# A change to a kernel

A Trainium2 kernel in Tile. Each change is traced through the code before it is run; then its result is given, and at the end why.

## The inputs

From the reference program:

~~~python
D_MODEL = 2048
BATCH = 1
SEQ = 256
DEPTH = 1
GRID_W = 64
CTX_LEN = 256
N_MIXERS = 4
ALPHA = (2.0 * DEPTH) ** 0.25
BETA = (8.0 * DEPTH) ** -0.25
Q_BLOCK = 128
ROPE_THETA = 10000.0
LN_EPS = 1e-6
RMS_EPS = 1e-6
N_MOD = 6
HEAD_DIM = 128
GQA_HEADS = D_MODEL // HEAD_DIM
GQA_KV_HEADS = GQA_HEADS // 4
GQA_GROUP = GQA_HEADS // GQA_KV_HEADS
GQA_QKV = (GQA_HEADS + 2 * GQA_KV_HEADS) * HEAD_DIM
DIFF_HEADS = D_MODEL // (2 * HEAD_DIM)
POOL_WINDOWS = (2, 4, 8, 16)
POOL_GROUP = D_MODEL // len(POOL_WINDOWS)
N_GROUPS = 4
EXPERTS_PER_GROUP = 4
N_EXPERTS = N_GROUPS * EXPERTS_PER_GROUP
TOP_K = 2
EXPERT_FF = 3 * D_MODEL // 8
kernel_name = "hybrid_interleaved_diffusion_trunk"
_drawn_inputs = setup_inputs
def setup_inputs(seed: int = 0) -> dict:
    key = jax.random.key(seed)
    ks = iter(jax.random.split(key, 32))
    d, L = D_MODEL, DEPTH
    nA, nB, nC, nD = _n_uses(0), _n_uses(1), _n_uses(2), _n_uses(3)
    def nrm(shape, std):
        return jax.random.normal(next(ks), shape, jnp.float32) * std
    return {
        'x': nrm((BATCH, SEQ, d), 1.0),
        'c': nrm((BATCH, d), 1.0),
        'ctx': nrm((BATCH, CTX_LEN, d), 1.0),
        'c_ctx': nrm((d,), 1.0),
        'mod_w': nrm((L, d, N_MOD * d), 0.5 * d ** -0.5),
        'mod_b': nrm((L, N_MOD * d), 0.02),
        'ln_g': 1.0 + nrm((L, 2, d), 0.05),
        'ln_b': nrm((L, 2, d), 0.02),
        'rt_grp_w': nrm((L, d, N_GROUPS), d ** -0.5),
        'rt_grp_b': nrm((L, N_GROUPS), 0.01),
        'rt_exp_w': nrm((L, d, N_EXPERTS), d ** -0.5),
        'rt_exp_b': nrm((L, N_EXPERTS), 0.01),
        'ex_w_gate': nrm((L, N_EXPERTS, d, EXPERT_FF), d ** -0.5),
        'ex_w_up': nrm((L, N_EXPERTS, d, EXPERT_FF), d ** -0.5),
        'ex_w_down': nrm((L, N_EXPERTS, EXPERT_FF, d), BETA * EXPERT_FF ** -0.5),
        'conv_in_w': nrm((nA, d, 3 * d), d ** -0.5),
        'conv_w': nrm((nA, 3, d), 3 ** -0.5),
        'conv_out_w': nrm((nA, d, d), BETA * d ** -0.5),
        'pool_w': nrm((nB, len(POOL_WINDOWS), POOL_GROUP, POOL_GROUP), BETA * POOL_GROUP ** -0.5),
        'pool_scale': 1.0 + nrm((nB, d), 0.1),
        'gqa_qkv_w': nrm((nC, d, GQA_QKV), d ** -0.5),
        'gqa_qk_norm': 1.0 + nrm((nC, 2, HEAD_DIM), 0.05),
        'gqa_out_w': nrm((nC, GQA_HEADS * HEAD_DIM, d), BETA * d ** -0.5),
        'diff_qkv_w': nrm((nD, d, 3 * d), d ** -0.5),
        'diff_lambda': nrm((nD, 4, HEAD_DIM), 0.1),
        'diff_subln': 1.0 + nrm((nD, 2 * HEAD_DIM), 0.05),
        'diff_out_w': nrm((nD, d, d), BETA * d ** -0.5),
    }
def setup_inputs(seed=0):
    import zlib
    import numpy as np
    out = dict(_drawn_inputs(seed))
    spreads = {}
    factors = {'mod_b': 3.306, 'rt_grp_b': 64.0, 'rt_exp_b': 46.954}
    for name, (base, spread) in spreads.items():
        noise = np.random.default_rng([zlib.crc32(name.encode()), seed]).standard_normal(out[name].shape)
        drawn = base * np.exp(spread * noise) if base else spread * noise
        out[name] = __import__('jax').numpy.asarray(drawn.astype(out[name].dtype))
    for name, factor in factors.items():
        out[name] = (out[name] * factor).astype(out[name].dtype)
    return out
~~~

## The kernel

This version passes the check below. Parts that the changes do not touch are left out, as marked.

~~~python
import os
from contextlib import ExitStack
import concourse.bass as bass
import concourse.tile as tile
from concourse import mybir
from concourse.masks import make_identity
from concourse._compat import with_exitstack
F32 = mybir.dt.float32
F32R = mybir.dt.float32r
BF16 = mybir.dt.bfloat16
I32 = mybir.dt.int32
AF = mybir.ActivationFunctionType
ALU = mybir.AluOpType
AX = mybir.AxisListType
ET = mybir.EngineType
PSUM = bass.MemoryType.PSUM
P = 128
D = 2048
KT = D // P
T = 256
FF = 768
NE = 16
ALPHA = 2.0 ** 0.25
EPS = 1e-6
BIG = 1.0e30
RING = 6
ACC_GROUPS = 4
YB = 4
DRIP = (1, 6, 3)
EXTRA = [0, 0, 2, 4, 6]
KGS = [2, 2, 4, 4, 4]
BEFORE = 2
EARLY = 3
AT = 1
QS = {2: ((0, 0), (2, 1), (1, 0), (3, 1)), 3: ((0, 1), (1, 1), (2, 0), (3, 1)), 4: ((0, 1), (1, 1), (2, 1), (3, 1))}
CG = 8
CAPS = [32, 128, 128, 128, 64, 64, 64] + [32] * 9
SEQ = [0, 15, 14, 1, 13, 12, 2, 11, 10, 3, 9, 4, 8, 5, 6, 7]
GROUPS = [[0], [15, 14, 13, 12], [1], [2], [11, 10, 9, 8], [3], [4, 5], [6, 7]]
PREPARE = {14: 2, 13: 3, 12: 4, 11: 5, 9: 6, 8: 7}
XG = [1, 0, 0, 0, 0, 0, 1, 0]
OVER_K = 2
NOV = NE * OVER_K
KSET = (1, 3)
PIECES = [(0, 512), (512, 512), (1024, 512), (1536, 256), (1792, 256)]
def packs():
    out = []
    for cap in (32, 64):
        rs, k = [r for r in SEQ if CAPS[r] == cap], P // cap
        out += [(rs[i : i + k] + [None] * k)[:k] for i in range(0, len(rs), k)]
    return out
@with_exitstack
def trunk_kernel(
    ctx: ExitStack,
    tc: tile.TileContext,
    x: bass.AP,
    c: bass.AP,
    mod_w: bass.AP,
    mod_b: bass.AP,
    ln_g: bass.AP,
    ln_b: bass.AP,
    rt_grp_w: bass.AP,
    rt_grp_b: bass.AP,
    rt_exp_w: bass.AP,
    rt_exp_b: bass.AP,
    ex_w_gate: bass.AP,
    ex_w_up: bass.AP,
    ex_w_down: bass.AP,
    conv_in_w: bass.AP,
    conv_w: bass.AP,
    conv_out_w: bass.AP,
    out: bass.AP,
):
    nc = tc.nc
    V, S, G, TE = nc.vector, nc.scalar, nc.gpsimd, nc.tensor
    const = ctx.enter_context(tc.tile_pool(name="const", bufs=1))
    ring = ctx.enter_context(tc.tile_pool(name="ring", bufs=RING))
    psum = ctx.enter_context(tc.tile_pool(name="psum", bufs=2, space=PSUM))
    p1_ctx = tc.tile_pool(name="p1", bufs=1)
    p1 = p1_ctx.__enter__()
    def mm_tile(name):
        return psum.tile([P, 512], F32, tag="mm", bufs=6, name=name)
    def aux_tile(name):
        return psum.tile([P, 512], F32, tag="aux", bufs=2, name=name)
    loads = []
    tiles = {}
    state, tenant = {"issued": 0, "ring": 0}, {}
    wide = {}
    def place(name, half, shape, dt=F32):
        return const.tile(shape, dt, tag=f"place{half}", name=name)
    def add_load(fn):
        loads.append(fn)
        return len(loads) - 1
    def get(i):
        while state["issued"] < min(len(loads), i + RING + 2):
            n = state["issued"]
            j = (n - wide["from"]) % (RING + 2)
            slot = j if wide["from"] <= n < wide["to"] and j < 2 else 2 + state["ring"] % RING
            if tenant.get(slot, wide["free"] if slot < 2 else -1) >= i:
                break
            tenant[slot] = n
            if slot < 2:
                w = place(f"w{n}", slot, [P, 2 * D])[:, :3072]
            else:
                w = ring.tile([P, 3072], F32, tag="w", name=f"w{n}")
                state["ring"] += 1
            loads[n](w)
            tiles[n] = w
            state["issued"] += 1
        return tiles[i]
    def rows(ap):
        return ap.rearrange("(t p) c -> p t c", p=P)
    mod_w0 = mod_w[0]
    cin = conv_in_w[0].rearrange("(t p) (a c) -> p a t c", p=P, a=3)
    cout = conv_out_w[0]
    def expert_loads(e, pieces=None):
        gu, dn = [], []
        one = (lambda src: src[0][e : e + 1]) if isinstance(e, int) else (lambda src: src[0][bass.ds(e, 1)])
        for q in range(4):
            for src in (ex_w_gate, ex_w_up):
                def fn(w, src=src, q=q):
                    s = one(src)[:, q * 512 : (q + 1) * 512, :]
                    nc.sync.dma_start(w, s.rearrange("o (p j) f -> p (o j f)", j=4))
                gu.append(add_load(fn))
        if pieces is None:
            for i in range(4):
                def fn(w, hf=i // 2, c0=i % 2 * 3072):
                    s = one(ex_w_down)[:, hf * 384 : hf * 384 + 384, :]
                    nc.sync.dma_start(w, s.rearrange("o (p j) f -> p (o j f)", j=3)[:, c0 : c0 + 3072])
                dn.append(add_load(fn))
            return gu, dn
        for c0, n in pieces:
            def fn(w, c0=c0, n=n):
                for hf in range(2):
                    s = one(ex_w_down)[:, hf * 384 : hf * 384 + 384, c0 : c0 + n]
                    nc.sync.dma_start(
                        w[:, hf * 3 * n : (hf + 1) * 3 * n].rearrange("p (j c) -> p j c", c=n),
                        s.rearrange("o (p j) f -> p (o j) f", j=3)
                    )
            dn.append((add_load(fn), c0, n))
        return gu, dn
    T1 = const.tile([P, P], F32, name="T1")
    T2 = const.tile([P, P], F32, name="T2")
    S.dma_start(T1[96:112, :], c.rearrange("o (t p) -> (o t) p", p=P))
    S.dma_start(T1[0:96, :], mod_b.rearrange("o (t p) -> (o t) p", p=P))
    S.dma_start(T2[0:32, :], ln_g[0].rearrange("a (t p) -> (a t) p", p=P))
    S.dma_start(T2[32:64, :], ln_b[0].rearrange("a (t p) -> (a t) p", p=P))
    S.dma_start(T2[64:112, :], conv_w[0].rearrange("a (t p) -> (a t) p", p=P))
    ident = const.tile([P, P], F32, name="ident")
    make_identity(nc, ident)
    selG = const.tile([P, 1], F32, name="selG")
    V.memset(selG, 0.0)
    for g in range(4):
        V.memset(selG[32 * g : 32 * g + 1, :], 1.0)
    onesF = p1.tile([P, 1], F32, name="onesF")
    V.memset(onesF, 1.0)
    def pad(n):
        const.tile([P, n], F32, name=f"pad{n}")
    xt = const.tile([P, 2, D], F32, name="xt")
    for h in range(2):
        S.dma_start(xt[:, h, :], x[0, h * P : (h + 1) * P, :])
    pt = aux_tile("pt1")
    TE.transpose(pt[:, :112], T1[:112, :], ident[:112, :112])
    T1t = p1.tile([P, 112], F32, name="T1t")
    V.tensor_copy(T1t[:, :], pt[:, :112])
    modbT = T1t[:, :96]
    sT = const.tile([P, KT], F32, name="sT")
    S.activation(sT[:, :], T1t[:, 96:112], AF.Silu)
    pt = aux_tile("pt2")
    TE.transpose(pt[:, :112], T2[:112, :], ident[:112, :112])
    T2t = const.tile([P, 112], F32, name="T2t")
    V.tensor_copy(T2t[:, :], pt[:, :112])
    m5, m5_sums = {}, []
    G4 = const.tile([P, KT], F32, name="G4")
    B3 = const.tile([P, KT], F32, name="B3")
    GB = const.tile([P, 2, KT], F32, name="GB")
    rsum = const.tile([P, 20], F32, name="rsum")
    lrow = const.tile([P, T], F32, name="lrow")
    modT = p1.tile([P, 6, KT], F32, name="modT")
    eps = const.tile([P, 1], F32, name="eps")
    V.memset(eps, EPS)
    def row_bcast(ps, src, n, r0):
        for i in range(4):
            TE.matmul(ps[:, i * P : (i + 1) * P], ident[:n, r0 + i : r0 + i + 1].to_broadcast([n, P]), src[:n, :],
                      start=True, stop=True)
    pending, queue = [], []
    def mod_load(m, c0, n, t0, nt):
        def load(w):
            nc.sync.dma_start(
                w[:, : nt * n].rearrange("p (t c) -> p t c", c=n),
                rows(mod_w0[t0 * P : (t0 + nt) * P, m * D + c0 : m * D + c0 + n]),
            )
        return load
    def gemv_cols(m, c0, n, on_vector=False):
        box = {}
        nb, k0 = n // P, c0 // P
        def late():
            pt = aux_tile(f"gc{m}_{c0}")
            for i in range(nb):
                TE.transpose(pt[:, i * P : (i + 1) * P], box["r"][:, i * P : (i + 1) * P], ident)
            sm = const.tile([P, 4], F32, tag="gsum", bufs=2, name=f"gs{m}_{c0}")
            V.tensor_reduce(out=sm[:, :nb], in_=pt[:, :n].rearrange("p (i c) -> p i c", i=nb)[:, :, :: 1 if on_vector else 32],
                            axis=AX.X, op=ALU.add)
            V.scalar_tensor_tensor(
                out=modT[:, m, k0 : k0 + nb], in0=sm[:, :nb], scalar=1.0 if m in (1, 4) else 0.0,
                in1=modbT[:, m * KT + k0 : m * KT + k0 + nb], op0=ALU.add, op1=ALU.add)
        per = min(KT, 3072 // n)
        for t0 in range(0, KT, per):
            nt = min(per, KT - t0)
            def work(w, t0=t0, nt=nt):
                if t0 == 0 and not on_vector:
                    box["ps"] = aux_tile(f"gv{m}_{c0}")
                for k in range(nt):
# ... lines 214 to 218 left out
                    elif kt == 0:
                        def fn(ws=ws):
                            box["r"] = p1.tile([P, 512], F32, tag="rows", bufs=2, name=f"rows{m}{c0}")
                            S.mul(box["r"][:, :n], ws, sT[:, 0:1])
                        queue.append(fn)
                    else:
                        def fn(ws=ws, kt=kt):
                            V.scalar_tensor_tensor(out=box["r"][:, :n], in0=ws, scalar=sT[:, kt : kt + 1],
                                                   in1=box["r"][:, :n], op0=ALU.mult, op1=ALU.add)
                            if kt == KT - 1:
                                pending.append(late)
                        queue.append(fn)
                if t0 + nt == KT and not on_vector:
                    box["r"] = p1.tile([P, 512], F32, tag="rows", bufs=2, name=f"rows{m}{c0}")
                    S.copy(box["r"][:, :n], box["ps"][:, :n])
                    pending.append(late)
            yield mod_load(m, c0, n, t0, nt), work
    def gemv_rows(m, q, dst, tile_fn, done):
# ... lines 237 to 252 left out
    def gemv_vector(q, dst):
        def finish():
            o = slice(32 * q, 32 * q + 32)
            V.tensor_tensor(out=dst[o], in0=dst[o], in1=bias_rows[2][o], op=ALU.add)
            ps = aux_tile(f"gb2{q}")
            TE.matmul(ps[:, :], onesF.to_broadcast([P, P]), dst, start=True, stop=True)
            S.copy(dst, ps[:, :])
        for t0, nt in ((0, 6), (6, 6), (12, 4)):
            def work(w, t0=t0, nt=nt):
                for k in range(nt):
                    def fn(ws=w[:, k * 512 : (k + 1) * 512], kt=t0 + k):
                        if kt == 0:
                            S.mul(dst, ws, sT[:, 0:1])
                            return
                        V.scalar_tensor_tensor(out=dst, in0=ws, scalar=sT[:, kt : kt + 1], in1=dst, op0=ALU.mult, op1=ALU.add)
                        if kt == KT - 1:
                            pending.append(finish)
                    queue.append(fn)
            yield mod_load(2, q * 512, 512, t0, nt), work
    def finish_rows(m, q, dst):
        ps = aux_tile(f"gb{m}{q}")
        TE.matmul(ps[:, :], selG.to_broadcast([P, P]), dst, start=True, stop=True)
        S.copy(dst, ps[:, :])
    bias_rows = {}
    for m, pool in ((2, p1), (5, const)):
        bias_rows[m] = pool.tile([P, 512], F32, name=f"bias{m}")
        G.memset(bias_rows[m], 0.0)
        S.dma_start(bias_rows[m][0:128:32, :], mod_b[0, m * D : (m + 1) * D].rearrange("(q c) -> q c", c=512))
    io_i = const.tile([P, NE], I32, name="io_i")
    G.iota(io_i, pattern=[[1, NE]], base=0, channel_multiplier=0)
    io16 = const.tile([P, NE], F32, name="io16")
    V.tensor_copy(io16, io_i)
    first4 = const.tile([P, 4], F32, name="first4")
    V.tensor_scalar(out=first4, in0=io16[:, :4], scalar1=-1.0, scalar2=4.0, op0=ALU.mult, op1=ALU.add)
    kb = const.tile([P, NE], F32, name="kb")
    V.tensor_scalar(out=kb, in0=io16, scalar1=-1.0, scalar2=15.0, op0=ALU.mult, op1=ALU.add)
    V.memset(kb[:, 0:1], 100000.0)
    ones = const.tile([P, P], BF16, name="ones")
    V.memset(ones, 1.0)
    tri = const.tile([P, P], BF16, name="tri")
    V.memset(tri, 1.0)
    G.affine_select(out=tri, in_=tri, pattern=[[1, P]], compare_op=ALU.is_gt, fill=0.0, base=0, channel_multiplier=-1)
    sel20 = const.tile([P, 20], F32, name="sel20")
# ... lines 296 to 298 left out
    rb = const.tile([P, 20], F32, name="rb")
    S.dma_start(rb[:, 0:4], rt_grp_b.to_broadcast([P, 4]))
    S.dma_start(rb[:, 4:20], rt_exp_b.to_broadcast([P, 16]))
    rtw = p1.tile([P, KT, 32], F32, name="rtw")
# ... lines 303 to 305 left out
    ii = p1.tile([P, P], I32, tag="rows", bufs=2, name="ii_128")
    G.iota(ii, pattern=[[1, P]], base=1, channel_multiplier=0)
    iota = const.tile([P, P], F32, name="iota")
    V.tensor_copy(iota, ii)
    ii = p1.tile([P, NOV], I32, tag="rows", bufs=2, name="ii_ov")
    G.iota(ii, pattern=[[1, NOV]], base=1, channel_multiplier=0)
    io32 = const.tile([P, NOV], F32, name="io32")
    V.tensor_copy(io32, ii)
    one_f = const.tile([P, NOV], F32, name="one_f")
    V.memset(one_f, 1.0)
    over_cap = const.tile([P, OVER_K, NE], F32, name="over_cap")
# ... lines 317 to 319 left out
    def big_tile(name):
        return const.tile([P, 1536], F32, tag="acc", bufs=ACC_GROUPS, name=name)
# ... lines 322 to 325 left out
    def make_h(k0, nk):
        for pr in range(nk // 2):
# ... lines 328 to 332 left out
            for k in range(2):
# ... lines 334 to 337 left out
                ht = p1.tile([P, T], F32, tag="e", bufs=3, name=f"ht{kt}")
                S.activation(ht, src, AF.Identity, bias=sh, scale=sc)
                V.tensor_sub(hlo[:, kt, :], ht, hhi[:, kt, :].bitcast(F32))
    def split(src, n, name):
        hi = p1.tile([P, 1024], F32R, tag="whi", bufs=2, name=f"hi{name}")
        lo = p1.tile([P, 1024], F32R, tag="wlo", bufs=2, name=f"lo{name}")
        S.copy(hi[:, :n], src)
        V.tensor_sub(lo[:, :n], src, hi[:, :n].bitcast(F32))
        n = 2 if len(queue) > 3 else 1
        for fn in queue[:n]:
            fn()
        del queue[:n]
        return hi, lo
    carry = []
    def emit(high, low):
        high()
        old = carry[:]
        carry.clear()
        for fn in old:
            fn()
        carry.append(low)
    def emit_all():
        old = carry[:]
        carry.clear()
        for fn in old:
            fn()
    def cin_step(k0, nk, g, pss, first, last, then=None, hook=None):
        n = nk * 256
        def load(w):
            wv = w[:, : 3 * n].rearrange("p (a t c) -> p a t c", a=3, c=256)
            for a in range(3):
                nc.sync.dma_start(wv[:, a], cin[:, a, k0 : k0 + nk, g * 256 : (g + 1) * 256])
        def work(w):
            if first:
                pss.extend(mm_tile(f"ci{k0}_{g}{a}") for a in range(3))
            for a in range(3):
                hi, lo = split(w[:, a * n : (a + 1) * n], n, f"c{k0}_{g}{a}")
                if a == 1 and hook:
                    hook()
                def products(a, w_, parts, low):
                    for b in range(2):
                        for k in range(nk):
                            o = k * 256 + b * P
                            for i, h_ in enumerate(parts):
                                TE.matmul(pss[a][:, b * T : (b + 1) * T], w_[:, o : o + P], h_[:, k0 + k, :],
                                          start=first and not low and (b, k, i) == (0, 0, 0),
                                          stop=last and low and (b, k) == (1, nk - 1))
                def low(a=a, lo=lo):
                    products(a, lo, (hhi,), True)
                    if a == 2 and then:
                        then(pss)
                emit(lambda: products(a, hi, (hhi, hlo), False), low)
        return load, work
    def conv_group(g, gb, gc, val):
        u = p1.tile([P, 2, T], F32, tag="e", bufs=3, name=f"u{g}")
        V.tensor_mul(u.rearrange("p b t -> p (b t)"), val, gc)
        v = p1.tile([P, 2, T], F32, tag="e", bufs=3, name=f"v{g}")
        for b in range(2):
            ct = g * 2 + b
            w = [T2t[:, 64 + j * KT + ct : 64 + j * KT + ct + 1] for j in range(3)]
            S.mul(v[:, b, :], u[:, b, :], w[1])
            V.scalar_tensor_tensor(out=v[:, b, 1:], in0=u[:, b, : T - 1], scalar=w[0], in1=v[:, b, 1:],
                                   op0=ALU.mult, op1=ALU.add)
            V.scalar_tensor_tensor(out=v[:, b, : T - 1], in0=u[:, b, 1:], scalar=w[2], in1=v[:, b, : T - 1],
                                   op0=ALU.mult, op1=ALU.add)
        vf = v.rearrange("p b t -> p (b t)")
        V.tensor_mul(vf, vf, gb)
        yh = p1.tile([P, 2, T], F32R, tag="yhi", bufs=YB, name=f"yh{g}")
        yl = p1.tile([P, 2, T], F32R, tag="ylo", bufs=YB, name=f"yl{g}")
        S.copy(yh.rearrange("p b t -> p (b t)"), vf)
        V.tensor_sub(yl.rearrange("p b t -> p (b t)"), vf, yh.rearrange("p b t -> p (b t)").bitcast(F32))
        yhi[g], ylo[g] = yh, yl
    accs = [big_tile(f"acc{g}").rearrange("p (a t) -> p a t", a=3) for g in range(ACC_GROUPS)]
    mod2b = p1.tile([P, D], F32, name="mod2b")
    stats = const.tile([P, 2, 4, 6], F32, name="stats")
    def acc_step(i, g, hook=None):
        def then(pss):
            for a in range(3):
                if i == 0:
                    S.copy(accs[g][:, a, :], pss[a][:, :])
                else:
                    V.tensor_add(accs[g][:, a, :], accs[g][:, a, :], pss[a][:, :])
            if i == len(KGS) - 1:
                conv_group(g, accs[g][:, 0, :], accs[g][:, 1, :], accs[g][:, 2, :])
        return cin_step(sum(KGS[:i]), KGS[i], g, [], True, True, then, hook)
    def full_steps(g):
        def then(pss):
            gcs = p1.tile([P, 512], F32, tag="e", bufs=3, name=f"gcs{g}")
            S.copy(gcs, pss[1][:, :])
            conv_group(g, pss[0][:, :], gcs, pss[2][:, :])
        pss = []
        return [cin_step(kg * 4, 4, g, pss, kg == 0, kg == 3, then if kg == 3 else None) for kg in range(4)]
    rp = {}
    def router_prep():
        flush()
        V.tensor_mul(G4, T2t[:, 0:16], modT[:, 4, :])
        V.tensor_mul(B3, T2t[:, 32:48], modT[:, 4, :])
        V.tensor_add(B3, B3, modT[:, 3, :])
        t3 = p1.tile([P, KT, 32], F32, tag="rows", bufs=2, name="rtB")
        sums = const.tile([P, 40], F32, name="rsums")
        V.tensor_tensor(out=t3, in0=rtw, in1=B3[:, :, None].to_broadcast([P, KT, 32]), op=ALU.mult)
        V.tensor_reduce(out=sums[:, 0:20], in_=t3[:, :, 0:20].rearrange("p k c -> p c k"), axis=AX.X, op=ALU.add)
        V.tensor_tensor(out=rtw, in0=rtw, in1=G4[:, :, None].to_broadcast([P, KT, 32]), op=ALU.mult)
        V.tensor_reduce(out=sums[:, 20:40], in_=rtw[:, :, 0:20].rearrange("p k c -> p c k"), axis=AX.X, op=ALU.add)
        def late():
            ps = aux_tile("rsum")
            TE.matmul(ps[:, 0:40], onesF.to_broadcast([P, P]), sums, start=True, stop=True)
            V.tensor_add(rb, rb, ps[:, 0:20])
            V.tensor_copy(rsum, ps[:, 20:40])
            pt = aux_tile("gbT")
            TE.transpose(pt[:KT, 0:P], G4, ident)
            TE.transpose(pt[:KT, P : 2 * P], B3, ident)
            mask = const.tile([KT, 8], F32, name="gbmask")
            V.tensor_reduce(out=mask[:, 0:4], in_=ident[:KT, :KT].rearrange("k (q r) -> k r q", r=4), axis=AX.X, op=ALU.add)
            V.tensor_reduce(out=mask[:, 4:8], in_=ident[:KT, :KT].rearrange("k (q r) -> k q r", r=4), axis=AX.X, op=ALU.add)
            ps = aux_tile("gbP")
            for s in range(2):
                m = p1.tile([KT, 512], F32, tag="e", bufs=3, name=f"gbm{s}")
                V.tensor_tensor(
                    out=m.rearrange("k (j r a) -> k j r a", j=4, r=4),
                    in0=pt[:KT, s * P : (s + 1) * P].rearrange("k (a j) -> k j a", j=4)[:, :, None, :].to_broadcast([KT, 4, 4, 32]),
                    in1=mask[:, None, 0:4, None].to_broadcast([KT, 4, 4, 32]), op=ALU.mult)
                for j in range(4):
                    TE.matmul(ps[:, (s * 4 + j) * 4 : (s * 4 + j) * 4 + 4], m[:, j * P : (j + 1) * P], mask[:, 4:8],
                              start=True, stop=True)
            V.tensor_copy(GB.rearrange("p s (q j) -> p s q j", j=4), ps[:, 0:32].rearrange("p (s j q) -> p s q j", s=2, j=4))
        pending.append(late)
    def router_part(j):
        if j == 0:
            rp["lps"] = aux_tile("lps")
        for pr in range(2):
            ps = mm_tile(f"tT{j}{pr}")
            for k in range(2):
                kt = j * 4 + pr * 2 + k
                for h in range(2):
                    TE.transpose(ps[:, k * T + h * P : k * T + (h + 1) * P], xt[:, h, kt * P : (kt + 1) * P], ident)
            tt = p1.tile([P, 512], F32, tag="e", bufs=3, name=f"tt{j}{pr}")
            if pr == 0:
                S.copy(tt, ps[:, :])
            else:
                V.tensor_copy(tt, ps[:, :])
            for k in range(2):
                kt = j * 4 + pr * 2 + k
                g = kt % 4
                TE.matmul(rp["lps"][32 * g : 32 * g + 32, :T], rtw[:, kt, :], tt[:, k * T : (k + 1) * T],
                          start=kt < 4, stop=kt >= 12)
        if j == 3:
            V.tensor_copy(lrow, rp["lps"][:, :T])
    def cout_steps(half):
        def step(qt, j, pso):
            def load(w):
                nc.sync.dma_start(
                    w[:, :2048].rearrange("p (t c) -> p t c", c=512),
                    rows(cout[qt * 512 : (qt + 1) * 512, j * 512 : (j + 1) * 512]),
                )
            def products(pr, w_, ys, low):
                for k in range(2):
                    for h in range(2):
                        for i, y in enumerate(ys):
                            TE.matmul(pso[h][:, :], y[:, k, h * P : (h + 1) * P], w_[:, k * 512 : (k + 1) * 512],
                                      start=not low and (qt % 2, pr, k, i) == (0, 0, 0, 0),
                                      stop=low and (qt % 2, pr, k) == (1, 1, 1))
            def finish():
                if half and j > 0:
                    router_part(j - 1)
                for h in range(2):
                    xs = xt[:, h, j * 512 : (j + 1) * 512]
                    tmp = p1.tile([P, 512], F32, tag="e", bufs=3, name=f"t{half}{j}{h}")
                    V.tensor_mul(tmp, pso[h][:, :], mod2b[:, j * 512 : (j + 1) * 512])
                    if half == 0:
                        V.scalar_tensor_tensor(out=xs, in0=xs, scalar=ALPHA, in1=tmp, op0=ALU.mult, op1=ALU.add)
                    else:
                        V.tensor_add(xs, xs, tmp)
                        V.bn_stats(stats[:, h, j, :], xs)
                if half and j == 3:
                    router_part(3)
            def work(w):
                if qt % 2 == 0:
                    pso.extend(mm_tile(f"co{half}{j}{h}") for h in range(2))
                for pr in range(2):
                    hi, lo = split(w[:, pr * 1024 : (pr + 1) * 1024], 1024, f"o{qt}{j}{pr}")
                    yh, yl = yhi[qt * 2 + pr], ylo[qt * 2 + pr]
                    def low(pr=pr, lo=lo, yh=yh):
                        products(pr, lo, (yh,), True)
                        if qt % 2 and pr:
                            finish()
                    emit(lambda: products(pr, hi, (yh, yl), False), low)
            return load, work
        out = []
        for j in range(4):
            pso = []
            out += [step(qt, j, pso) for qt in (2 * half, 2 * half + 1)]
        return out
    def flush():
        while queue:
            queue.pop(0)()
        old = pending[:]
        pending.clear()
        for fn in old:
            fn()
    def h_mods(i):
        c0, n = sum(KGS[:i]) * P, KGS[i] * P
        return list(gemv_cols(0, c0, n)) + list(gemv_cols(1, c0, n))
    def h_hook(i):
        def fn():
            flush()
            make_h(sum(KGS[:i]), KGS[i])
        return fn
    def mods(m, q):
        if m == 5:
            if q == 0:
                t0, t1 = big_tile("m5_0"), big_tile("m5_1")
                m5.update({i: t0[:, i * 512 : (i + 1) * 512] for i in range(3)})
                m5[3], m5["spare"] = t1[:, :512], t1[:, 512:]
            o = m5[q]
            return list(gemv_rows(m, q, o, mm_tile, lambda: m5_sums.append(lambda: finish_rows(m, q, o))))
        q, on_vector = QS[m][q]
        if m == 2:
            o = mod2b[:, q * 512 : (q + 1) * 512]
            if on_vector:
                return list(gemv_vector(q, o))
            return list(gemv_rows(m, q, o, aux_tile, lambda: pending.append(lambda: finish_rows(m, q, o))))
        return list(gemv_cols(m, q * 512, 512, on_vector))
    def merge(a, b):
        out, nb = [], 0
        for i, st in enumerate(a):
            out.append(st)
            while nb < (i + 1) * len(b) // len(a):
                out.append(b[nb])
                nb += 1
        return out
    steps = h_mods(0) + [(None, lambda w: h_hook(0)())]
    late = [st for m in (2, 3, 4) for q in range(4) for st in mods(m, q)]
    last = [st for q in range(4) for st in mods(5, q)]
    NK = len(KGS)
    for i in range(NK):
        nxt = h_mods(i + 1) if i < NK - 1 else []
        nxt += late[sum(EXTRA[:i]) : sum(EXTRA[: i + 1])]
        steps += merge([acc_step(i, g) for g in range(ACC_GROUPS - 1)], nxt)
        steps += [acc_step(i, ACC_GROUPS - 1, h_hook(i + 1) if i < NK - 1 else None)]
    late = late[sum(EXTRA) :]
    rest = []
    for g in range(ACC_GROUPS, CG):
        fs = last_cin = full_steps(g)
        if g == ACC_GROUPS:
            fs = fs[:2] + [(None, lambda w: flush())] + cout_steps(0) + fs[2:]
        rest += fs
    steps += merge(rest[:-BEFORE], late) + [(None, lambda w: router_prep())]
    steps += merge(rest[-BEFORE:] + cout_steps(1), last[:EARLY]) + [(None, lambda w: emit_all())]
    todo, tail = [], []
    for dst, sts in ((todo, steps), (tail, last[EARLY:])):
        for load, work in sts:
            dst.append((add_load(load) if load else None, work))
    ld_exp = {0: expert_loads(0)}
    wide["free"] = todo[max(i for i, st in enumerate(steps) if st in last_cin)][0]
    wide["from"] = wide["free"] + 1 + RING
    wide["to"] = ld_exp[0][0][-1]
    for i, work in todo:
        old = pending[:]
        work(get(i) if i is not None else None)
        for fn in old:
            if fn in pending:
                pending.remove(fn)
                fn()
    p1_ctx.__exit__(None, None, None)
    def drip(n):
        for i, work in tail[:n]:
            work(get(i))
        del tail[:n]
    def ln_scalars(mv, rs, st):
        for h in range(2):
            V.bn_aggr(mv[:, h, :], st[:, h].rearrange("p a b -> p (a b)"))
        S.activation(rs, mv[:, :, 1], AF.Sqrt, bias=eps[:, :])
        V.reciprocal(rs, rs)
    xn = xt
    pad(40)
    mv1 = const.tile([P, 2, 2], F32, name="mv1")
    rs1 = const.tile([P, 2], F32, name="rs1")
    ln_scalars(mv1, rs1, stats)
    mu1 = mv1[:, :, 0]
    nmr1 = const.tile([P, 2], F32, name="nmr1")
    V.scalar_tensor_tensor(out=nmr1, in0=mu1, scalar=-1.0, in1=rs1, op0=ALU.mult, op1=ALU.mult)
    def normalize(tmps):
        for q in range(4):
            for h in range(2):
                o = xt[:, h, q * 512 : (q + 1) * 512]
                t = tmps[h][:, q % 2 * 512 : q % 2 * 512 + 512]
                ov, tv = o.rearrange("x (p j) -> x j p", j=4), t.rearrange("x (j p) -> x j p", j=4)
                if h == 0:
                    V.tensor_scalar(out=tv, in0=ov, scalar1=mu1[:, 0:1], scalar2=rs1[:, 0:1], op0=ALU.subtract,
                                    op1=ALU.mult)
                    S.copy(o, t)
                else:
                    S.activation(tv, ov, AF.Identity, bias=nmr1[:, 1:2], scale=rs1[:, 1:2])
                    G.tensor_copy(o, t)
    M = const.tile([P, 2, NE], F32, name="M")
    Wt = const.tile([P, 2, NE], F32, name="Wt")
    posR = const.tile([P, 2, NE], F32, name="posR")
    WR = const.tile([P, 2, NE], F32, name="WR")
    eid = const.tile([P, NE], F32, name="eid")
    eid_i = const.tile([P, NE], I32, name="eid_i")
    cntR = const.tile([P, NE], F32, name="cntR")
    WHY = "the values are the indices of experts, 0..15"
    def expert_id(r):
        return nc.values_load(eid_i[0:1, r : r + 1], engines=[ET.SP], min_val=0, max_val=NE - 1,
                              skip_runtime_bounds_check_because=WHY)
    with tc.tile_pool(name="p2", bufs=1) as p2:
        sums = {}
        def acc():
            if "acc" not in sums:
                sums["acc"] = place("acc", 0, [P, 2, D])
            return sums["acc"]
        sp0 = big_tile("parts")
        sp1 = big_tile("parts1")
        parts = [(a.bitcast(F32R), b.bitcast(F32R)) for a, b in (
            (sp0[:, 0:512], sp0[:, 512:1024]), (sp0[:, 1024:1536], sp1[:, 0:512]), (sp1[:, 512:1024], sp1[:, 1024:1536]))]
        turn_of = {"n": 0, "y": 0}
        def split(src, n):
            hi, lo = parts[turn_of["n"] % 3]
            turn_of["n"] += 1
            S.copy(hi[:, :n], src)
            V.tensor_sub(lo[:, :n], src, hi[:, :n].bitcast(F32))
            return hi, lo
        T2a = p2.tile([P, P], F32, name="T2a")
        def y_tile():
            turn_of["y"] += 1
            return m5["spare"][:, turn_of["y"] % 2 * 512 : turn_of["y"] % 2 * 512 + 512]
        def residual():
            S.mul(T2a[:112, :], T2[:112, :], ALPHA)
            for q in range(4):
                for i, r0 in ((0, 0), (1, 32)):
                    ps = aux_tile(f"lr0{i}{q}")
                    row_bcast(ps, T2a, 112, r0 + q * 4)
                    for h in range(2):
                        o = acc()[:, h, q * 512 : (q + 1) * 512]
                        if i == 0:
                            V.tensor_tensor(out=o.rearrange("x (p j) -> x p j", j=4),
                                            in0=xn[:, h, q * 512 : (q + 1) * 512].rearrange("x (j p) -> x p j", j=4),
                                            in1=ps[:, :].rearrange("x (p j) -> x p j", j=4), op=ALU.mult)
                        else:
                            V.tensor_add(o, o, ps[:, :])
        rows_g, rows_b = [], []
        def last_rows():
            for dst, r0 in ((rows_g, KT), (rows_b, 32 + KT)):
                t = p2.tile([P, D], F32, tag="xg1" if r0 == KT else "xg0", name=f"rows{r0}")
                dst.extend(t[:, q * 512 : (q + 1) * 512] for q in range(4))
                for q in range(4):
                    ps = aux_tile(f"lr1{q}{r0}")
                    row_bcast(ps, T2, 112, r0 + q * 4)
                    S.copy(dst[q], ps[:, :])
        def sum_m5():
            for fn in m5_sums:
                fn()
        inc = p2.tile([P, NOV], F32, name="ov_inc")
        nov_i = p2.tile([P, 1], I32, name="nov_i")
        oe_i = p2.tile([P, NOV], I32, name="oe_i")
        ov_ctr = p2.tile([P, 1], F32, name="ov_ctr")
        def overflow_list():
            act = p2.tile([P, OVER_K, NE], F32, name="ov_act")
            V.tensor_tensor(out=act, in0=cntR[:, None, :].to_broadcast([P, OVER_K, NE]), in1=over_cap, op=ALU.is_gt)
            actf = act.rearrange("p k r -> p (k r)")
            V.tensor_tensor_scan(out=inc, data0=one_f, data1=actf, initial=0.0, op0=ALU.mult, op1=ALU.add)
            V.tensor_copy(nov_i, inc[:, NOV - 1 : NOV])
            V.tensor_mul(inc, inc, actf)
            osel = p2.tile([P, 1024], F32, tag="xg1", name="osel").rearrange("p (i j) -> p i j", j=NOV)
            V.tensor_tensor(out=osel, in0=inc[:, None, :].to_broadcast([P, NOV, NOV]),
                            in1=io32[:, :, None].to_broadcast([P, NOV, NOV]), op=ALU.is_equal)
            e2 = p2.tile([P, OVER_K, NE], F32, name="e2")
            V.tensor_copy(e2, eid[:, None, :].to_broadcast([P, OVER_K, NE]))
            V.tensor_tensor(out=osel, in0=osel,
                            in1=e2.rearrange("p k r -> p (k r)")[:, None, :].to_broadcast([P, NOV, NOV]), op=ALU.mult)
            oe = p2.tile([P, NOV], F32, name="oe")
            V.tensor_reduce(out=oe, in_=osel, axis=AX.X, op=ALU.add)
            V.tensor_copy(oe_i, oe)
            V.memset(ov_ctr, 0.0)
        fs = p2.tile([P, 2, len(PIECES), 6], F32, name="fs")
        mv2 = p2.tile([P, 2, 2], F32, name="mv2")
        rs2 = p2.tile([P, 2], F32, name="rs2")
        def stats2(c0, n):
            for i, (a, m) in enumerate(PIECES):
                if c0 <= a < c0 + n:
                    for h in range(2):
                        V.bn_stats(fs[:, h, i, :], acc()[:, h, a : a + m])
        def scalars():
            ln_scalars(mv2, rs2, fs)
        KR = [kt for kt in range(KT) if kt % 4 in KSET]
        KF = [kt for kt in range(KT) if kt not in KR]
        tick = {"n": 0}
        def modulate(dst, src, kt):
            tick["n"] += 1
            if tick["n"] % 2:
                S.activation(dst, src, AF.Identity, bias=GB[:, 1, kt : kt + 1], scale=GB[:, 0, kt : kt + 1])
            else:
                V.tensor_scalar(out=dst, in0=src, scalar1=GB[:, 0, kt : kt + 1], scalar2=GB[:, 1, kt : kt + 1],
                                op0=ALU.mult, op1=ALU.add)
        def gather(slots, name, tag="xg0"):
            oh = p2.tile([P, 2, P], F32, tag="oh", bufs=2, name=f"oh{name}")
            off = 0
            for ps_, cc in slots:
                for h in range(2):
                    V.tensor_scalar(out=oh[:, h, off : off + cc], in0=iota[:, :cc], scalar1=ps_[:, h, :],
                                    scalar2=None, op0=ALU.is_equal)
                off += cc
            n = off
            segs, off, xo = [], 0, 0
            big = None
            for _, cc in slots:
                segs.append((off, cc, xo))
                off += cc
                if cc == 128:
                    xf = p2.tile([P, len(KF), P], F32, tag="xf", name=f"xf{name}")
                    xh = p2.tile([P, len(KR), P], F32R, tag="xh", name=f"xh{name}")
                    xl = p2.tile([P, len(KR), P], F32R, tag="xl", name=f"xl{name}")
                    big = (xf, xh, xl)
                else:
                    xo += cc
            xg = p2.tile([P, KT, P], F32, tag=tag, name=f"xg{name}") if xo else None
            per = 512 // n
            for k0 in range(0, KT, per):
# ... lines 757 to 762 left out
                for k in range(kn):
                    kt = k0 + k
                    for o, cc, xo in segs:
# ... lines 766 to 774 left out
                        t = p2.tile([P, P], F32, tag="xt", bufs=2, name=f"xt{name}{kt}")
# ... lines 776 to 779 left out
        def scatter_matrix(ps_, wt_, name):
            ohw = p2.tile([P, 2, P], F32, tag="oh2", name=f"ow{name}")
            for h in range(2):
                V.tensor_scalar(out=ohw[:, h, :], in0=iota, scalar1=ps_[:, h, :], scalar2=wt_[:, h, :],
                                op0=ALU.is_equal, op1=ALU.mult)
            ps = aux_tile(f"sm{name}")
            for h in range(2):
                TE.transpose(ps[:, h * P : (h + 1) * P], ohw[:, h, :], ident)
            st = p2.tile([P, 2, P], F32, tag="st", bufs=2, name=f"sT{name}")
            S.copy(st.rearrange("p h t -> p (h t)"), ps[:, :256])
            return st
        def pack_matrices(rs):
            n, cc = len(rs), P // len(rs)
            oh2 = p2.tile([P, 2, 2 * P], F32, tag="oh2", name=f"o2_{rs[0]}")
# ... lines 794 to 803 left out
            st = p2.tile([P, n, 2, P], F32, tag="stp", name=f"st_{rs[0]}")
# ... lines 805 to 812 left out
        def down_rows(dn, a, al, cc, name, out, mid, at, pieces):
# ... lines 814 to 817 left out
            for c0, n in pieces:
                where.append((off // 512, off % 512))
                off += n // k
            begun = set()
# ... lines 822 to 846 left out
            def finish():
                for (c0, n), (bank, off) in zip(pieces, where):
                    out(banks[bank][:, off : off + n // k], c0, n)
            return finish
        def run_expert(lds, xs, cc, name, out, between=(), mid=None, at=0, before=None, pieces=None):
# ... lines 852 to 883 left out
            if cc == 128:
                a = [p2.tile([P, P], F32R, tag=f"acth{i}", name=f"ah{name}{i}") for i in range(6)]
                al = [p2.tile([P, P], F32R, tag=f"actl{i}", name=f"al{name}{i}") for i in range(6)]
            else:
                at_ = p2.tile([P, 6, 64], F32, tag="act", bufs=2, name=f"a{name}")
                a = [at_[:, i, :cc] for i in range(6)]
            for hf in range(1 if cc == 32 else 2):
                gs = p2.tile([P, 384], F32, tag="gs", bufs=2, name=f"gs{name}{hf}")
# ... lines 892 to 912 left out
            def down(ld, c0, n):
                w = get(ld)
                ps = mm_tile(f"dn{name}{c0}")
                for i in range(6):
                    st_, sp_ = i == 0, i == 5
                    ws = w[:, i * n : (i + 1) * n]
                    g_, f = P // cc, n * cc // P
                    for g in range(g_):
                        o = (g + out.turn) % g_ * cc
                        TE.matmul(ps[o : o + cc, :f], a[i], ws[:, f * g : f * g + f], start=st_, stop=sp_)
                return ps
# ... lines 924 to 932 left out
        def m5_cols(p0, pn, c0, n):
            return m5[c0 // 512][p0 : p0 + pn, c0 % 512 : c0 % 512 + n]
        class Alone:
            turn = 0
            def __init__(self, pr, wr, name, then=None):
                self.name, self.then = name, then
                self.st = scatter_matrix(pr, wr, name)
            def __call__(self, ps, c0, n):
                y = y_tile()
                V.tensor_tensor(out=y[:, :n], in0=ps[:, :n], in1=m5_cols(0, P, c0, n), op=ALU.mult)
                for h in range(2):
                    ps = mm_tile(f"sc{self.name}{c0}{h}")
                    TE.matmul(ps[:, :n], self.st[:, h, :], y[:, :n], start=True, stop=True)
                    o = acc()[:, h, c0 : c0 + n]
                    V.tensor_tensor(out=o, in0=o, in1=ps[:, :n], op=ALU.add)
                if self.then:
                    self.then(c0, n)
        class Packed:
            state, clear = {}, False
            def __init__(self, rs, r, name, then=None):
                self.rs, self.turn, self.name, self.then = rs, rs.index(r), name, then
                self.last = r == [x for x in rs if x is not None][-1]
                if self.turn == 0:
                    if "Y" not in sums:
                        sums["Y"] = place("Y", 1, [P, 2, D])
                    self.state[rs[0]] = sums["Y"][:, 4 // len(rs) - 1, :]
                    self.clear = None in rs
                self.y = self.state[rs[0]]
                if self.last:
                    self.st = pack_matrices(rs)
            def __call__(self, ps, c0, n):
# ... lines 964 to 967 left out
                for g in range(k):
                    p0, c = (g + self.turn) % k * cc, c0 + g * f
                    y = self.y[p0 : p0 + cc, c : c + f]
                    V.tensor_tensor(out=y, in0=ps[p0 : p0 + cc, :f], in1=m5_cols(p0, cc, c, f), op=ALU.mult)
                if not self.last:
                    return
                per = min(k, 512 // f)
# ... lines 975 to 984 left out
        L = p2.tile([P, 2, 20], F32, name="L")
# ... lines 986 to 994 left out
        normalize([p2.tile([P, 1024], F32, tag=t, name=f"n{t}") for t in ("xf", "stp")])
        def small(shape, name):
            return p2.tile([P] + shape, F32, name=name)
        f4 = first4[:, None, :].to_broadcast([P, 2, 4])
        def first_max(val, name):
            m = small([2], f"m{name}")
            V.tensor_reduce(out=m, in_=val, axis=AX.X, op=ALU.max)
            e = small([2, 4], f"e{name}")
            V.tensor_tensor(out=e, in0=val, in1=m[:, :, None].to_broadcast([P, 2, 4]), op=ALU.is_equal)
            V.tensor_tensor(out=e, in0=e, in1=f4, op=ALU.mult)
            fm = small([2], f"fm{name}")
            V.tensor_reduce(out=fm, in_=e, axis=AX.X, op=ALU.max)
            V.tensor_tensor(out=e, in0=e, in1=fm[:, :, None].to_broadcast([P, 2, 4]), op=ALU.is_equal)
            return m, e
# ... lines 1009 to 1022 left out
        Mb = p2.tile([P, 2, NE], BF16, name="Mb")
# ... lines 1024 to 1034 left out
        pos = const.tile([P, 2, NE], F32, name="pos")
# ... lines 1036 to 1044 left out
        big = p2.tile([P, NE, NE], F32, tag="gs", bufs=2, name="big")
# ... lines 1046 to 1049 left out
        PM = p2.tile([P, NE, NE], F32, tag="oh2", name="PM")
# ... lines 1051 to 1084 left out
        def places(r):
            pr, wr = (pos, Wt) if r == 0 else (posR, WR)
            return pr[:, :, r : r + 1], wr[:, :, r : r + 1]
        def prepare(i):
            xg, big = gather([(places(r)[0], CAPS[r]) for r in GROUPS[i]], f"p{i}", f"xg{XG[i]}") if i else xg_first
            off = 0
            for r in GROUPS[i]:
                xgs[r] = (xg[:, :, off : off + CAPS[r]] if CAPS[r] < 128 else None, big)
                off += CAPS[r] if CAPS[r] < 128 else 0
# ... lines 1094 to 1097 left out
        for r in SEQ:
# ... lines 1099 to 1103 left out
            else:
                out_r = Packed(pack_of[r], r, f"e{r}_", then)
            mid = (lambda: prepare(PREPARE[r])) if r in PREPARE else None
            extra = {SEQ[0]: [sum_m5], SEQ[2]: [overflow_list, residual], SEQ[-1]: [last_rows]}.get(r, [])
            done = run_expert(ld_exp[r], xgs[r], CAPS[r], f"e{r}_", out_r, extra, mid, AT, done,
# ... lines 1109 to 1112 left out
        with tc.For_i(0, nov, 1) as it:
# ... lines 1114 to 1116 left out
            sel = p2.tile([P, OVER_K, NE], F32, name="osl")
            self_ = sel.rearrange("p k r -> p (k r)")
            V.tensor_scalar(out=self_, in0=inc, scalar1=ov_ctr, scalar2=None, op0=ALU.is_equal)
            op_ = p2.tile([P, 2, 1], F32, name="opos")
            ow_ = p2.tile([P, 2, 1], F32, name="owt")
            oc_ = p2.tile([P, 1], F32, name="ocap")
            t3 = p2.tile([P, OVER_K, NE], F32, name="ot3")
# ... lines 1124 to 1143 left out
_INS = ['x', 'c', 'mod_w', 'mod_b', 'ln_g', 'ln_b', 'rt_grp_w', 'rt_grp_b', 'rt_exp_w', 'rt_exp_b',
        'ex_w_gate', 'ex_w_up', 'ex_w_down', 'conv_in_w', 'conv_w', 'conv_out_w']
_OUTS = [((1, 256, 2048), 'float32')]
def kernel(**inputs):
# ... lines 1148 to 1154 left out
    for name in _INS:
        a = _np.ascontiguousarray(inputs[name])
        arrays[f"in_{name}_dram"] = a
        args.append(nc.dram_tensor(f"in_{name}_dram", a.shape, _mybir.dt.from_np(a.dtype), kind="ExternalInput").ap())
    for i, (shape, dtype) in enumerate(_OUTS):
        dt = _mybir.dt.from_np(_np.dtype(dtype))
        args.append(nc.dram_tensor(f"out_{i}_dram", shape, dt, kind="ExternalOutput").ap())
# ... lines 1162 to 1166 left out
~~~

## The check

Each version is built for the chip and then run in the instruction-level simulator with its race detector on. The run must end, and the outputs must be finite and agree with the reference within bounds. A version can fail by a data race, a semaphore race, a deadlock, NaN or inf, wrong values, a read of memory that it has not written, or a refusal by the build. The simulator fills memory that was never written with NaN and refuses most reads of bytes that still belong to an earlier tile. Tile gives a tile its slot at its first write; tiles of one tag take their slots in the order in which the code first writes them, while other ready work may be reordered; a deadlock over slots is found when the kernel is built.

## Change 1, to the kernel above

~~~diff
--- before.py
+++ after.py
@@ -29,7 +29,6 @@
 DRIP = (1, 6, 3)
 EXTRA = [0, 0, 2, 4, 6]
 KGS = [2, 2, 4, 4, 4]
-BEFORE = 2
 EARLY = 3
 AT = 1
 QS = {2: ((0, 0), (2, 1), (1, 0), (3, 1)), 3: ((0, 1), (1, 1), (2, 0), (3, 1)), 4: ((0, 1), (1, 1), (2, 1), (3, 1))}
@@ -523,10 +522,9 @@
                             finish()
                     emit(lambda: products(pr, hi, (yh, yl), False), low)
             return load, work
-        out = []
-        for j in range(4):
-            pso = []
-            out += [step(qt, j, pso) for qt in (2 * half, 2 * half + 1)]
+        out, pso = [], [[] for _ in range(4)]
+        for qt, j in ((0, 0), (0, 1), (1, 0), (1, 1), (0, 2), (1, 2), (0, 3), (1, 3)):
+            out.append(step(2 * half + qt, j, pso[j]))
         return out
     def flush():
         while queue:
@@ -582,8 +580,9 @@
         if g == ACC_GROUPS:
             fs = fs[:2] + [(None, lambda w: flush())] + cout_steps(0) + fs[2:]
         rest += fs
-    steps += merge(rest[:-BEFORE], late) + [(None, lambda w: router_prep())]
-    steps += merge(rest[-BEFORE:] + cout_steps(1), last[:EARLY]) + [(None, lambda w: emit_all())]
+    co = cout_steps(1)
+    steps += merge(rest, late) + co[:2] + [(None, lambda w: router_prep())]
+    steps += merge(co[2:], last[:EARLY]) + [(None, lambda w: emit_all())]
     todo, tail = [], []
     for dst, sts in ((todo, steps), (tail, last[EARLY:])):
         for load, work in sts:
~~~

### Trace

1. Diff, hunk by hunk.
 - `BEFORE = 2` is deleted; its two uses go in the last hunk.
 - `cout_steps` now creates four `pso` lists up front and emits steps in the order (qt,j) = (0,0),(0,1),(1,0),(1,1),(0,2),(1,2),(0,3),(1,3). This touches PSUM tag "mm" (6 slots), tags "whi" and "wlo" (2 each), "e" (3), and the ring loads.
 - The main schedule: all of `rest` is merged with `late`, then `co[:2]`, then `router_prep`, then `co[2:]` merged with `last[:EARLY]`. This touches `rtw`, `modT`, the "aux" tag, and the load order behind `wide`.

2. Names and indices. `step(2 * half + qt, j, pso[j])` gives qt 0..1 for half 0 and 2..3 for half 1. `work` extends `pso` when `qt % 2 == 0`, so the qt=0 step of each j comes before its qt=1 step in the new order: (0,0) before (1,0), (0,1) before (1,1). `BEFORE` has no remaining use in the printed code. `co` has 8 steps, and each is used once.

3. Accumulation flags. For one j the first matmul has `start` at `(qt % 2, pr, k, i) == (0, 0, 0, 0)` and the last low product has `stop`. With j=0 and j=1 both open, does one group's start clear the other's bits? Each `mm_tile` is [P,512] F32, that is 2048 bytes, one whole bank. The Trainium skill's page on PSUM limits the clearing to the bank containing the output, so groups in different banks do not disturb each other.

4. Deferred low products. `emit` runs `high()` and then the old carry. Step (0,0) pr1's low is issued after step (0,1) pr0's high. It closes over its own `lo`, `yh` and its own step's `pso`, so the j is right. `finish` is reached only under `if qt % 2 and pr`, after both halves of that j.

5. Router order in half 1. `finish` for j=1 calls `router_part(0)`, which reads `rtw` and columns 0..511 of `xt`. That `finish` is carried from step (1,1) to the first emit of step (0,2). `router_prep` stands after `co[:2]`, before (1,0) and (1,1), so `rtw` is scaled first. Columns 0..511 were finished by j=0's `finish`, run in the first emit of (1,1). Later parts read j=1 and j=2 columns after their finishes, since those run in order of j.

6. `router_prep` calls `flush()`, and `merge(rest, late)` has placed all of `late` by then, so `modT` for m=3 and 4 is complete. Its own `late` joins `pending` and runs after the work of the next step, (1,0). It takes "aux" tiles `rsum`, `gbT`, `gbP` before `lps` is made in `router_part(0)`. No aux tile is held meanwhile by m=5, since that one passes `mm_tile`.

7. `wide["free"]` is the load of the last step belonging to `last_cin`. Formerly other loads could fall after it in the same way; the code computes the index from `steps`, so it follows the new list. The `place` tiles are still only used for loads from `free + 1 + RING`, past the last `cin` load.

8. Now the count of "mm" slots in half 0. The lines are `fs = fs[:2] + [(None, lambda w: flush())] + cout_steps(0) + fs[2:]`. `full_steps(4)` shares one `pss`: kg=0 does `pss.extend(mm_tile(...) for a in range(3))`, and the tiles are read only by `then` at kg=3. kg=3 is in `fs[2:]`, after `cout_steps(0)`. So 3 of 6 slots are held throughout.
 Step (0,0): `co00`, `co01` take slots 4 and 5. They are read only by `finish` of j=0, which needs the products of step (1,0).
 Step (0,1): products for pr0, k=0, h=0 write `co010`, the sixth. For h=1 they write `co011`, the seventh. All six are held: three ci, two of j=0, and `co010`.

9. Did the old order not also reach seven? It did: after step (1,0), the first high of (0,1) is issued before the carried low of (1,0) pr1. There the low products had `lo` and `yh` already available, needing no new "whi" slot. The scheduler may run that ready work ahead, then `finish` with "e" tiles reads `co00` and `co01` and frees two slots. The waiting first write could then go on.

10. Can the same rescue happen now? Slots 4 and 5 need step (1,0): its pr0 calls `split`, which takes `p1.tile([P, 1024], F32R, tag="whi", bufs=2, ...)`. The whi tiles in order of first write are: (0,1) pr0, (0,1) pr1, (1,0) pr0.
 `hi` of (0,1) pr0 is read by the h=1 products into `co011`, which have no bank. `hi` of (0,1) pr1 is read by h=1 products into the same tile. Neither can be released, so both slots of "whi" are occupied, and (1,0) pr0 cannot be written. Tag order also forbids it to overtake.

11. Other ways out of the wait. The three ci tiles need kg=2 and kg=3, whose `split` calls come later still in "whi". `co010` needs step (1,1), later too. The carried low of (0,0) pr1 is ready and runs, but it closes no group: qt is 0, and no `finish` follows. The `late` steps left for this merge are m=3 and 4, on aux tiles or the vector path, and free no mm slot. Hence the cycle: `co011` waits for `co00` or `co01`; these wait for `hi` of (1,0) pr0; that waits for a whi slot; that waits for matmuls into `co011`.

12. Half 1 briefly: no ci tile is open there, 4 tiles for j=0 and 1 plus short-lived `tT` tiles and the m=5 one. The m=5 body is left out, so that count is not closed, but it comes later.

13. Weighing. The value order, accumulation and router order hold. The slot cycle in half 0 is certain on every schedule, since it rests on 3+2+2 = 7 tiles against 6, and on the two whi slots. It is met when the build allocates slots, before any simulation. The forecast is a deadlock found by the build.

Verdict before the run: it deadlocks (chance of passing: 4 in 100).

### Result

The version deadlocked.

~~~text
DeadlockException: Deadlock detected!
Tile co011_2608 (needed by I-2617, InstMatmult from kernel.py::496) is waiting for a slot of tag 'mm' of pool 'psum' (bufs=6); all of that tag's slots are held by ci0_40_2349, ci0_41_2350, ci0_42_2351, co000_2561, co001_2562, co010_2607.
Tile hio100_2649 (needed by I-2651, InstTensorCopy from kernel.py::343) is waiting for a slot of tag 'whi' of pool 'p1' (bufs=2); all of that tag's slots are held by hio010_2609, hio011_2627.
Tile w111_4377 (needed by I-4378, InstDMACopy from kernel.py::488) is waiting for a slot of tag 'place0' of pool 'const' (bufs=1); all of that tag's slots are held by hhi_183.
Tile w112_4379 (needed by I-4380, InstDMACopy from kernel.py::488) is waiting for a slot of tag 'place1' of pool 'const' (bufs=1); all of that tag's slots are held by hlo_184.
Tile w77_2797 (needed by I-2798, InstDMACopy from kernel.py::188) is waiting for a slot of tag 'w' of pool 'ring' (bufs=6); all of that tag's slots are held by w66_2557, w68_2603, w70_2645, w72_2686, w74_2740, w76_2788.
If the tiles on a line above must be live at the same time, raise bufs= for their tag or give some of them another tag.
  line 1161, in kernel: with _tile.TileContext(nc) as tc:
~~~

## Trying a fix

Steps 8, 10 and 11 found it: co011_2608 has no slot because ci0_40 to ci0_42, co000, co001 and co010 fill 'mm', while hio100 waits behind hio010 and hio011. Half 0 must finish j=0 before opening j=1; half 1 has no such ci tiles held.

~~~diff
--- before.py
+++ after.py
@@ -524,5 +524,6 @@
             return load, work
         out, pso = [], [[] for _ in range(4)]
-        for qt, j in ((0, 0), (0, 1), (1, 0), (1, 1), (0, 2), (1, 2), (0, 3), (1, 3)):
+        first = ((0, 0), (0, 1), (1, 0), (1, 1)) if half else ((0, 0), (1, 0), (0, 1), (1, 1))
+        for qt, j in first + ((0, 2), (1, 2), (0, 3), (1, 3)):
             out.append(step(2 * half + qt, j, pso[j]))
         return out
~~~

Half 0 returns to the order of the passing kernel. Half 1 keeps the interleave: the low products of group 7 are emitted in step (0,0), so its ci tiles can drain before j=1 needs banks. Later come four co tiles, likely one m=5 tile, and tT tiles that drain in turn: six. One late load now follows the last cin load, before its carried low products, which is the main remaining risk for the place tiles, but that low needs only loads already issued. Chance of passing: 86 in 100.

The patched version passed the check.

The run confirms the cause and the room in half 1; the patched version was not run on a chip. The patch cures the fault and gives up the interleaving in half 0 only. "Half 0 must finish j=0 before opening j=1" is too strong: `finish` is still carried past the high products that open j=1. "Half 1 has no such ci tiles held" is false until its first `emit`. The m=5 count guessed at left-out lines. Splicing half 0 before group 4 is another place, untested.

## Why change 1 failed

The deciding rule is the slot rule stated with the check: a tile takes its slot at its first write, and tiles of one tag are first written in code order.

Before the change, step (1,0) stood ahead of (0,1) in both halves. The products that close j=0 then already had their "whi" and "wlo" tiles when the seventh "mm" tile had to wait, so they could run and free two banks.

On a chip. The build stops while the instructions are being ordered, so no program exists and nothing reaches a chip.

The trace in hindsight. Steps 8, 10 and 11 decided it, and the message confirms the slot holders that steps 8 and 10 count.

Step 12 is false in "no ci tile is open there": the last group's low is in `carry` when the first `emit` of half 1 runs `high()`, so three ci tiles plus `co100` and `co101` make five of six. That same `emit` then issues the low products and the reads that close the ci tiles.

Steps 8, 9 and 11 write `co00` and `co01`; `co{half}{j}{h}` gives `co000` and `co001`.

Step 12's account of m=5 rests partly on left-out bodies. The patched version keeps half 1's order and the moved `router_prep`, which settles the half-1 doubt under this check. Step 9's account of the old order fits the repair.

To carry over. When steps that open and close PSUM accumulators are interleaved, count the tiles held open by the surrounding code at every call site. Then check whether the step that frees a slot must first take a slot in another tag whose holders wait for the missing one.
